# A change to a kernel

A Trainium2 kernel in Tile. Each change is traced through the code before it is run; then its result is given, and at the end why.

## The inputs

From the reference program:

~~~python
D_MODEL = 1024
BATCH = 1
SEQ = 512
DEPTH = 2
EPS = 1e-6
NEG_INF = -1e30
FORCED_SCORE = 1e9
NSA_HEADS = 8
NSA_KV_GROUPS = 2
NSA_HEAD_DIM = 64
CMP_BLOCK = 32
CMP_STRIDE = 16
CMP_HIDDEN = 256
SEL_BLOCK = 64
SEL_TOP_N = 16
WINDOW = 512
NSA_Q_BLOCK = 64
MLA_HEADS = 8
MLA_Q_RANK = 256
MLA_KV_RANK = 128
MLA_NOPE_DIM = 64
MLA_ROPE_DIM = 32
MLA_V_DIM = 64
ROPE_THETA = 10000.0
ATTN_Q_BLOCK = 128
REL_BUCKETS = 32
REL_MAX_DIST = 128
CONV_WIDTH = 3
D_FF = 2816
N_EXPERTS = 8
TOP_K = 2
D_FF_EXPERT = 1408
MOE_ROW_BLOCK = 256
NSA_Q_W = NSA_HEADS * NSA_HEAD_DIM
NSA_KV_W = NSA_KV_GROUPS * NSA_HEAD_DIM
NSA_GATE_W = NSA_HEADS * 3
EVEN_IN_SIZES = (NSA_Q_W,) + (NSA_KV_W,) * 6 + (NSA_GATE_W, MLA_Q_RANK, MLA_KV_RANK, MLA_ROPE_DIM)
EVEN_IN_W = sum(EVEN_IN_SIZES)
MIX_OUT_W = NSA_HEADS * NSA_HEAD_DIM + MLA_HEADS * MLA_V_DIM
kernel_name = 'hybrid_nsa_mla_shortconv_moe'
~~~

The reference program's inputs, by name, type and shape:

~~~text
x: float32 [1, 512, 1024]
rel_bias: float32 [32, 8]
ev_mix_norm: float32 [1, 1024]
ev_w_in: float32 [1, 1024, 1720]
nsa_q_norm: float32 [1, 64]
nsa_k_norm: float32 [1, 3, 64]
nsa_cmp_pos: float32 [1, 2, 32, 64]
nsa_cmp_w1: float32 [1, 2, 2048, 256]
nsa_cmp_w2: float32 [1, 2, 256, 64]
mla_cq_norm: float32 [1, 256]
mla_ckv_norm: float32 [1, 128]
mla_w_uq: float32 [1, 256, 768]
mla_w_ukv: float32 [1, 128, 1024]
mla_q_norm: float32 [1, 96]
mla_k_norm: float32 [1, 96]
ev_w_out: float32 [1, 1024, 1024]
ev_ffn_norm: float32 [1, 1024]
ffn_w_gate: float32 [1, 1024, 2816]
ffn_w_up: float32 [1, 1024, 2816]
ffn_w_down: float32 [1, 2816, 1024]
od_mix_norm: float32 [1, 1024]
od_w_in: float32 [1, 1024, 3072]
conv_w: float32 [1, 3, 1024]
od_w_out: float32 [1, 1024, 1024]
od_ffn_norm: float32 [1, 1024]
moe_w_router: float32 [1, 1024, 8]
moe_b_router: float32 [1, 8]
moe_w_gate: float32 [1, 8, 1024, 1408]
moe_w_up: float32 [1, 8, 1024, 1408]
moe_w_down: float32 [1, 8, 1408, 1024]
~~~

## The kernel

This version passes the check below. Parts that the changes do not touch are left out, as marked.

~~~python
import math
from contextlib import ExitStack
from itertools import count
import numpy as np
import concourse.bass as bass
import concourse.tile as tile
from concourse import mybir
from concourse.bass import ds
from concourse.masks import make_identity
from concourse._compat import with_exitstack
F32 = mybir.dt.float32
F32R = mybir.dt.float32r
# ... lines 13 to 15 left out
OP = mybir.AluOpType
AX = mybir.AxisListType
PSUM = bass.MemoryType.PSUM
DRAM = bass.MemoryType.DRAM
ET = mybir.EngineType
T = 512
D = 1024
NT = T // 128
KD = D // 128
# ... lines 25 to 27 left out
EPS = 1e-6
BIG = 1e30
FF = 2816
NF = FF // 128
E = 8
FE = 1408
NFE = FE // 128
XT = 32
AHEAD = 2
# ... lines 37 to 42 stand in the diff
CW = 2048
PW = 1024
IN_GROUPS = ((0, 512), (512, 512), (1024, 256), (1280, 440))
MOE_GROUPS = ((0, 512), (512, 512), (1024, 384))
DN_BLOCKS = ((0, 4), (4, 4), (8, 3))
def ffn_order():
    order, waiting = [], []
    for f in range(NF):
        order.append(("up", f))
        if f % 2 == 1:
            if waiting:
                order.append(("down", waiting.pop(0)))
            if f % 4 == 1:
                waiting.append((0, 2) if f == 1 else (f - 3, 4))
    return order + [("down", w) for w in waiting]
FFN_ORDER = ffn_order()
def _kblocks(w, n):
    k = w.shape[0] // 128
    return np.ascontiguousarray(w.reshape(k, 128, n).transpose(1, 0, 2)).reshape(-1)
def _pair(ws):
    return np.concatenate([_kblocks(w, w.shape[1]).reshape(128, -1) for w in ws], axis=1).reshape(-1)
def lay_out(i):
# ... lines 65 to 67 left out
    a["w_ev_in"] = np.concatenate([_kblocks(w[kb * 512:(kb + 1) * 512, c:c + n], n)
                                   for c, n in IN_GROUPS for kb in range(2)])
    w = f["nsa_cmp_w1"][0]
    a["w_cmp1"] = np.concatenate([_kblocks(w[s, kb * 1024:(kb + 1) * 1024], 256)
                                  for s in range(2) for kb in range(2)])
# ... lines 73 to 78 left out
    a["w_ev_out"] = np.concatenate([_kblocks(w[kb * 512:(kb + 1) * 512, c:c + 512], 512)
                                    for kb in range(2) for c in (0, 512)])
    w = f["od_w_out"][0]
    a["w_od_out"] = np.concatenate([_kblocks(w[kb * 512:(kb + 1) * 512, c:c + 512], 512)
                                    for c in (0, 512) for kb in range(2)])
    col = lambda w, j: w[:, j * 128:(j + 1) * 128]
    g, u = f["ffn_w_gate"][0], f["ffn_w_up"][0]
    a["w_gu"] = np.concatenate([_pair([col(g, j), col(u, j)]) for j in range(NF)])
    w = [col(f["od_w_in"][0], b * KD + j) for j in range(KD) for b in (1, 2, 0)]
    a["w_od_in"] = np.concatenate([_pair(w[j:j + 2]) for j in range(0, 3 * KD, 2)])
    w = f["ffn_w_down"][0]
    a["w_down"] = np.concatenate([_kblocks(w[r:r + 256], D) for r in range(0, FF, 256)])
    for name, src in (("w_eg", "moe_w_gate"), ("w_eu", "moe_w_up")):
        w = f[src][0]
        a[name] = np.stack([np.concatenate([_kblocks(w[e, kb * 512:(kb + 1) * 512, c:c + n], n)
                                            for c, n in MOE_GROUPS for kb in range(2)]) for e in range(E)])
# ... lines 95 to 105 left out
    pp[:, PP_CONV:PP_CONV + 24] = f["conv_w"][0].reshape(3, KD, 128).transpose(2, 1, 0).reshape(128, 24)
    pp[:, PP_WR:PP_WR + 64] = f["moe_w_router"][0].reshape(KD, 128, E).transpose(1, 0, 2).reshape(128, 64)
# ... lines 108 to 114 left out
PP_GQ, PP_GK, PP_CQ, PP_CKV, PP_MQ, PP_MK, PP_POS, PP_CONV, PP_WR = 0, 1, 4, 6, 7, 8, 9, 41, 65
# ... lines 116 to 153 left out
class Buf:
    def __init__(self, region, shape, dtype):
        self.region, self.shape, self.dtype = region, shape, dtype
        self.log, self.tile, self.before, self.over = [], None, None, False
        self.last, region.last = region.last, self
    def start(self):
        if self.before is None:
            last = self.last
# ... lines 162 to 165 left out
    def __call__(self):
        if self.tile is None:
            self.tile = self.region.pool.tile(self.shape, self.dtype, name=self.region.tag, tag=self.region.tag, bufs=1)
# ... lines 169 to 173 left out
    def touch(self, op, part, write):
        assert not self.over, self.region.tag
        deps = set(self.start())
        deps.update(o for o, p, w in self.log if (w or write) and (p is None or part is None or p == part))
        self.log.append((op, part, write))
        return deps
class View:
    def __init__(self, buf, part, cut):
        self.buf, self.part, self.cut = buf, part, cut
# ... lines 183 to 186 left out
class Region:
    def __init__(self, pool, tag):
        self.pool, self.tag, self.last = pool, tag, None
    def buf(self, shape, dtype=F32):
        return Buf(self, shape, dtype)
class Ring:
    def __init__(self, *regions):
        self.regions, self.n = regions, 0
    def buf(self, shape, dtype=F32):
        self.n += 1
        return self.regions[(self.n - 1) % len(self.regions)].buf(shape, dtype)
class Plan:
    RATE = {"PE": (0.01, 2400.0), "ACT": (0.052, 1200.0), "DVE": (0.069, 960.0), "POOL": (0.15, 476.0),
            "DMA": (0.0, 720.0)}
    WAIT = {("PE", "PE"): 0.06, ("ACT", "ACT"): 0.04, ("DVE", "DVE"): 0.13, ("POOL", "POOL"): 0.1,
            ("PE", "ACT"): 0.2, ("PE", "DVE"): 0.2, ("ACT", "PE"): 0.28, ("DVE", "PE"): 0.25,
            ("ACT", "DVE"): 0.14, ("DVE", "ACT"): 0.12, ("ACT", "POOL"): 0.16, ("DVE", "POOL"): 0.16,
            ("POOL", "ACT"): 0.07, ("POOL", "DVE"): 0.06}
    def __init__(self):
        self.ops = []
    def add(self, engine, n, issue, reads=(), writes=()):
        fixed, rate = self.RATE[engine]
        op = len(self.ops)
        deps = set()
        for bufs, write in ((reads, False), (writes, True)):
            for b in bufs:
                buf, part = b if isinstance(b, tuple) else (b, None)
                deps |= buf.touch(op, part, write)
        deps.discard(op)
        self.ops.append((engine, fixed + n / rate, issue, deps))
    def run(self):
        n = len(self.ops)
        after = [[] for _ in range(n)]
        for j, (_, _, _, deps) in enumerate(self.ops):
            for d in deps:
                after[d].append(j)
        engine = [o[0] for o in self.ops]
        wait = lambda d, j: 2.0 if engine[d] == "DMA" else self.WAIT.get((engine[d], engine[j]), 0.2)
# ... lines 225 to 229 left out
        free = dict.fromkeys(self.RATE, 0.0)
# ... lines 231 to 234 left out
        for _ in range(n):
            start, _, j = min((max(free[e], ready[j]), -rest[j], j) for e in can for j in can[e])
            e, cost, issue, _ = self.ops[j]
            can[e].remove(j)
            free[e] = start + cost
            issue()
            for a in after[j]:
                left[a] -= 1
                ready[a] = max(ready[a], free[e] + wait(j, a))
                if not left[a]:
                    can[self.ops[a][0]].add(a)
class Weights:
    def __init__(self, nc):
        self.nc = nc
        self.chunks, self.raw, self.pieces = [], {}, []
        self.raw_free, self.part_free = [], []
        self.loaded = self.ready = self.used = 0
    def room(self, pool, raw, parts):
        self.raw_free += [(pool, f"{pool.name}r{i}") for i in range(raw)]
        self.part_free += [(pool, f"{pool.name}p{i}") for i in range(parts)]
    def add(self, src, offset, *shapes, keep=False):
        m = sum(k * n for k, n in shapes)
        at = 0
        for k, n in shapes:
            self.add_part(src, offset, m, at, k, n, keep)
            at += k * n
        return offset + 128 * m
# ... lines 262 to 267 stand in the diff
                ap, m = self.chunks[self.loaded]
                pool, tag = slot = self.raw_free.pop(0)
                t = pool.tile([128, PW], F32, name=tag, tag=tag, bufs=1)
                self.nc.sync.dma_start(t[:, :m], ap)
                self.raw[self.loaded] = t, slot
                self.loaded += 1
            elif (pieces and self.ready < len(self.pieces) and self.pieces[self.ready].chunk in self.raw
                  and self.part_free):
                pieces -= 1
                p = self.pieces[self.ready]
                self.ready += 1
# ... lines 279 to 284 stand in the diff
                self.nc.vector.tensor_tensor(p.t[:, 1, :m], src, p.t[:, 0, :m].bitcast(F32), op=OP.subtract)
                if p.keep:
                    p.raw, p.raw_slot = self.raw.pop(p.chunk)
                else:
                    self.raw_free.append(self.raw.pop(p.chunk)[1])
            else:
                return
    def use(self):
        while self.ready <= self.used:
            before = self.ready
            self.pump(1)
            assert self.ready > before
        self.used += 1
        return self.pieces[self.used - 1]
    def done(self, *pieces, splits=99):
        self.part_free += [p.slot for p in pieces]
        self.pump(splits)
    def let_go(self, *pieces):
        self.raw_free += [p.raw_slot for p in pieces]
        self.pump(0)
    def resume(self, chunks, ahead):
        self.loaded, self.ready = chunks, self.used
        self.used -= ahead
        held = [p.slot[1] for p in self.pieces[self.used:self.ready]]
# ... lines 309 to 321 stand in the diff
        for _ in range(halves):
            self.grow()
    def grow(self):
        for u, v in (("h", self.h), ("l", self.l)):
            tag = f"{self.tag}{len(v)}{u}"
            v.append(self.pool.tile([128, 4, T], F32R, name=tag, tag=tag, bufs=1))
    @classmethod
    def of(cls, h, l):
        a = cls.__new__(cls)
        a.h, a.l = h, l
        return a
    def hi(self, k, s):
        return self.h[k // 4][:, k % 4, s]
    def lo(self, k, s):
        return self.l[k // 4][:, k % 4, s]
@with_exitstack
def kernel_body(ctx: ExitStack, tc: tile.TileContext, A, out, stop=None):
    nc = tc.nc
    PE, DVE, ACT, POOL = nc.tensor, nc.vector, nc.scalar, nc.gpsimd
    ctx.enter_context(tc.manual_schedule())
    cst = ctx.enter_context(tc.tile_pool(name="cst", bufs=1))
    small = ctx.enter_context(tc.tile_pool(name="small", bufs=2))
    dram = ctx.enter_context(tc.tile_pool(name="scratch", bufs=1, space=DRAM))
    lx = ctx.enter_context(ExitStack())
    act = lx.enter_context(tc.tile_pool(name="act", bufs=1))
# ... lines 347 to 350 left out
    def bcast(row, n, off=0):
        return bass.AP(tensor=row.tensor, offset=row.offset + off, ap=[[0, 128], [1, n]])
    def load_gain(n):
        nc.sync.dma_start(gain, bcast(A["gains"], D, n * D))
# ... lines 355 to 358 left out
    POOL.memset(mhalf, -0.5)
    W = Weights(nc)
    wx = ctx.enter_context(ExitStack())
    def weight_room(name, raw, parts):
        W.room(wx.enter_context(tc.tile_pool(name=name, bufs=1, side="right")), raw, parts)
    weight_room("wa", 0, 3)
    def add_pairs(src, off, times, k, n):
        for _ in range(times):
            for half in range(2):
                W.add_part(src, off, 2 * k * n, half * k * n, k, n)
            off += 128 * 2 * k * n
    for s in MIX_ORDER:
        if s in range(4):
            c, n = IN_GROUPS[s]
            add_pairs(A["w_ev_in"], D * c, 2, 2, n)
        elif s in ("c0", "c1"):
            add_pairs(A["w_cmp1"], 128 * 4096 * int(s[1]), 2, 4, 256)
        elif s == "c2":
            W.add(A["w_cmp2"], 0, (4, DH))
        elif s in ("lq0", "lq1"):
            W.add(A["w_uq"], 128 * 768 * int(s[2]), (2, 384))
        elif s == "lkv":
            W.add(A["w_ukv"], 0, (1, 1024))
    add_pairs(A["w_ev_out"], 0, 4, 2, 512)
# ... lines 383 to 389 stand in the diff
    off = 0
    for _ in range(3 * KD // 2):
        off = W.add(A["w_od_in"], off, (KD, 128), (KD, 128))
    off = 0
    for _ in range(4):
        off = W.add(A["w_od_out"], off, (2, 512), (2, 512))
    ng, nd = D * FE, FE * D
    for e in range(E):
        off = e * ng
        for _, n in MOE_GROUPS:
            for a in ("w_eg", "w_eu"):
                W.add(A[a], off, (2, n), (2, n), keep=True)
                W.add(A[a], off + 128 * 4 * n, (2, n), (2, n), keep=True)
            off += 128 * 8 * n
        off = e * nd
# ... lines 405 to 414 stand in the diff
    def rsqrt_mean(dst, ss, n):
        p, m = ss.shape[0], ss.shape[1]
        DVE.tensor_scalar(dst, ss, 1.0 / n, EPS, op0=OP.mult, op1=OP.add)
        POOL.tensor_tensor(dst, dst, mhalf[:p, :m], op=OP.pow)
    def normer(xT, tile_of, psum, tag, kept=lambda i, xn: None):
        xs, sums, halves, factors = {}, {}, {}, {}
        left, right = slice(0, D // 2), slice(D // 2, D)
        def early(i):
            xn = xs[i] = tile_of()
            ss = halves[i] = work.tile([128, 1], F32, name="sh")
            ACT.activation(xn[:, left], x[i][:, left], AF.Square, accum_out=ss)
            DVE.tensor_scalar(ss, ss, D * EPS, None, op0=OP.add)
        def squares(i):
            ss = sums[i] = small.tile([128, 1], F32, name="ss")
            if i in halves:
                ACT.activation(xs[i][:, right], x[i][:, right], AF.Square, accum_out=ss)
# ... lines 431 to 433 left out
        def factor(i):
            rs = factors[i] = small.tile([128, 1], F32, name="rs")
            if i in halves:
                DVE.tensor_scalar(rs, sums[i], halves[i], 1.0 / D, op0=OP.add, op1=OP.mult)
                POOL.tensor_tensor(rs, rs, mhalf[:, :1], op=OP.pow)
            else:
                rsqrt_mean(rs, sums[i], D)
        def scale(i):
            for s in (left, right) if i in halves else (slice(0, D),):
# ... lines 443 to 448 left out
        def transpose(i):
            xn = xs.pop(i)
            for b in range(2):
                pt = psum.tile([128, 4, 128], F32, name="pt", tag=tag)
                for j in range(4):
                    PE.transpose(pt[:, j], xn[:, (4 * b + j) * 128:(4 * b + j + 1) * 128], ident)
                split(xT.h[b][:, :, i * 128:(i + 1) * 128], xT.l[b][:, :, i * 128:(i + 1) * 128], pt)
# ... lines 456 to 459 left out
    with ExitStack() as l0:
        plan = Plan()
        op = plan.add
        mix = l0.enter_context(tc.tile_pool(name="mix", bufs=1))
        bank = l0.enter_context(tc.tile_pool(name="bank", bufs=1, space=PSUM))
# ... lines 465 to 477 left out
        def halves(hi, lo, src, n, dst, reads, scale=None):
            if scale is None:
                op("ACT", n, lambda: ACT.copy(hi(), src()), reads, dst[:1])
                op("DVE", n, lambda: DVE.tensor_tensor(lo(), src(), hi().bitcast(F32), op=OP.subtract),
                   [*reads, dst[0]], dst[1:])
            else:
                op("ACT", n + 110, lambda: ACT.activation(hi(), src(), AF.Copy, scale=scale()), reads, dst[:1])
                op("DVE", n + 60, lambda: DVE.scalar_tensor_tensor(lo(), src(), scale(), hi().bitcast(F32), op0=OP.mult,
                                                              op1=OP.subtract), [*reads, dst[0]], dst[1:])
        def factors(buf, rs, ss, n, width):
            op("DVE", n, lambda: DVE.tensor_scalar(rs(), ss(), 1.0 / width, EPS, op0=OP.mult, op1=OP.add), (), [buf])
            op("POOL", 70 + 78 * n, lambda: POOL.tensor_tensor(rs(), rs(), mhalf[:rs().shape[0], :n], op=OP.pow), (), [buf])
        chunk_bufs = {}
        def take():
            j = W.used
            W.used += 1
            p = W.pieces[j]
            if p.chunk not in chunk_bufs:
                ap, size = W.chunks[p.chunk]
                raw = chunk_bufs[p.chunk] = raws.buf([128, PW])
                op("DMA", size, lambda: nc.sync.dma_start(raw()[:, :size], ap), (), [raw])
            raw = chunk_bufs[p.chunk]
            part = parts.buf([128, 2, PW], F32R)
            m = p.k * p.n
            p.slot = (part.region.pool, part.region.tag)
            src = lambda: raw()[:, p.at:p.at + m]
            def high():
                p.t = part()
                ACT.copy(p.t[:, 0, :m], src())
            op("ACT", m + 50, high, [raw], [part])
            op("DVE", m, lambda: DVE.tensor_tensor(p.t[:, 1, :m], src(), p.t[:, 0, :m].bitcast(F32), op=OP.subtract),
# ... lines 509 to 561 left out
            op("DVE", D + 60, lambda: DVE.scalar_tensor_tensor(xn(), x(), rs(), gb(), op0=OP.mult, op1=OP.mult),
               [x, sm, gb], [xn])
# ... lines 564 to 566 left out
                def transpose(b=b, pt=pt):
                    for j in range(4):
                        PE.transpose(pt()[:, j], xn()[:, (4 * b + j) * 128:(4 * b + j + 1) * 128], ident)
# ... lines 570 to 587 left out
        def project(gi, evac):
            n = IN_GROUPS[gi][1]
            pos = [early_u.buf([128, 512]) for _ in range(NT)]
            for kb in range(4):
                p, part = take()
                for i in range(NT):
                    def go(i=i, kb=kb, p=p):
                        s = slice(i * 128, (i + 1) * 128)
                        for k in range(2):
                            a = 2 * kb + k
                            mm3(pos[i]()[:, :n], Xh[a // 4]()[:, a % 4, s], Xl[a // 4]()[:, a % 4, s], p.hi(k), p.lo(k),
                                a == 0, a == KD - 1)
# ... lines 600 to 607 left out
            op("DVE", n * width, lambda: DVE.tensor_reduce(ss(), sq()[:, :n * width].rearrange("p (n d) -> p n d", d=width),
                                                           axis=AX.X, op=OP.add), [sq], [sm])
# ... lines 610 to 613 left out
            op("DVE", 512, lambda: DVE.tensor_tensor(qn()[:, i].rearrange("p (h d) -> p h d", d=DH),
                                                     p().rearrange("p (h d) -> p h d", d=DH),
                                                     rs()[:, :, None].to_broadcast([128, 8, DH]), op=OP.mult),
               [p, sm], [qn[i]])
# ... lines 618 to 641 left out
            op("DVE", 1, lambda: DVE.tensor_scalar(sm()[:, 1:2], sm()[:, 1:2], 2.0, None, op0=OP.mult), (), [sm])
# ... lines 643 to 647 left out
            op("DVE", 24, lambda: DVE.tensor_scalar(gates()[:, i], gates()[:, i], 1.0, None, op0=OP.add), (), [gates[i]])
# ... lines 649 to 651 left out
        op("DVE", 1, lambda: DVE.tensor_scalar(gq8, pp[:, PP_GQ:PP_GQ + 1], DH ** -0.5, None, op0=OP.mult), [consts], [gq8b])
        def transposes(reads, src, n=128, ring=early_t):
            pt = ring.buf([128, T])
            def go():
                for i in range(NT):
                    PE.transpose(pt()[:n, i * 128:(i + 1) * 128], src(i), ident)
# ... lines 658 to 665 left out
                op("DVE", 570, lambda s=s, o=o, t=t: DVE.scalar_tensor_tensor(
                    t()[o], pt()[s], gq8[s], t()[s].bitcast(F32), op0=OP.mult, op1=OP.subtract), [pt, gq8b, t[0]], [t[1]])
# ... lines 668 to 683 left out
                    op("DVE", 256, lambda g=g, hf=hf, c=c, n=n, pos=pos: DVE.tensor_tensor(
                        c()[:, :, g, :n], CT()[:, :, g, hf:], pos[:, :, None].to_broadcast([128, 8, n]), op=OP.add),
                       [CT], [c[g]])
        def compress(s):
            pb = early_t.buf([128, 512])
            p = lambda: pb()[:64, :256]
            for q in range(4):
                w, part = take_whole()
                c = CD[s][q // 2]
                def go(q=q, w=w, c=c):
                    for k in range(4):
                        PE.matmul(p(), c()[:, 4 * (q % 2) + k].rearrange("p g c -> p (g c)"), w(k),
                                  start=q == 0 and k == 0, stop=q == 3 and k == 3)
# ... lines 697 to 699 left out
            op("DVE", 256, lambda: DVE.tensor_scalar(t(), t(), 0.044715, 1.0, op0=OP.mult, op1=OP.add), (), [t])
            op("DVE", 256, lambda: DVE.tensor_tensor(t(), p(), t(), op=OP.mult), [pb], [t])
            op("ACT", 256, lambda: ACT.activation(t(), t(), AF.Tanh, scale=math.sqrt(2.0 / math.pi)), (), [t])
            op("DVE", 256, lambda: DVE.tensor_scalar(t(), t(), 1.0, 0.5, op0=OP.add, op1=OP.mult), (), [t])
            op("DVE", 256, lambda: DVE.tensor_tensor(hc()[:, s], p(), t(), op=OP.mult), [pb, t], [hc[s]])
        def compress2():
            w, part = take()
            pcs = []
            for s in range(2):
# ... lines 709 to 716 left out
                def go(s=s, h=h, pc=pc):
                    for j in range(2):
                        mm3(pc()[:64], h()[:, 0, j], h()[:, 1, j], w.hi(2 * s + j), w.lo(2 * s + j), j == 0, j == 1)
# ... lines 720 to 727 left out
            op("DVE", 128, lambda: DVE.tensor_scalar(kc(), pk()[:64][:, None, :].to_broadcast([64, 2, DH]), rs(), None,
                                                     op0=OP.mult), [pk, sm], [t])
# ... lines 730 to 747 left out
                op("POOL", 64, lambda a=a, j=j, t=t, gg=gg: POOL.tensor_tensor(rt()[:, a, j], t, gg, op=OP.mult), [consts], [rt])
# ... lines 749 to 754 left out
                    op("POOL", n, lambda j=j, half=half: POOL.tensor_tensor(v(j), src(j), tabs(2 * half + j), op=OP.mult),
                       [*reads, rt], [t[j]])
                op("POOL", n, lambda half=half, o=o: POOL.tensor_tensor(dst(half), v(0), v(1), op=o), [t], writes)
# ... lines 758 to 773 left out
        def up_q(i, c, wq, part):
            pb, t, sm = early_u.buf([128, 512]), spare.buf([128, 512]), tiny.buf([128, 32])
            p4 = lambda: pb()[:, :384].rearrange("p (h d) -> p h d", d=96)
            raw = lambda: t()[:, 384:].rearrange("p (h d) -> p h d", d=32)
            ss, rs = lambda: sm()[:, :4], lambda: sm()[:, 4:8]
            s = slice(i * 128, (i + 1) * 128)
            def go():
                for k in range(2):
                    PE.matmul(pb()[:, :384], mq[k]()[:, s], wq(k), start=k == 0, stop=k == 1)
# ... lines 783 to 786 left out
            op("DVE", 384, lambda: DVE.tensor_reduce(ss(), t()[:, :384].rearrange("p (h d) -> p h d", d=96), axis=AX.X,
                                                     op=OP.add), [t["s"]], [sm])
            factors(sm, rs, ss, 4, 96)
            op("DVE", 256, lambda: DVE.tensor_tensor(q4()[:, :, :64], p4()[:, :, :64], rs()[:, :, None].to_broadcast(
                [128, 4, 64]), op=OP.mult), [pb, sm], [qm[i, c]])
            op("DVE", 128, lambda: DVE.tensor_tensor(raw(), p4()[:, :, 64:], rs()[:, :, None].to_broadcast([128, 4, 32]),
                                                     op=OP.mult), [pb, sm], [t["r"]])
# ... lines 794 to 808 left out
            op("DVE", 256, lambda: DVE.tensor_reduce(ss(), sq(), axis=AX.X, op=OP.add), [t], [sm])
            op("DVE", 4, lambda: DVE.tensor_scalar(ss(), ss(), krss()[:, i:i + 1], None, op0=OP.add), [krss], [sm])
            factors(sm, rs, ss, 4, 96)
            op("DVE", 256, lambda: DVE.tensor_tensor(k4()[:, :, :64], k4()[:, :, :64], rs()[:, :, None].to_broadcast(
                [128, 4, 64]), op=OP.mult), [sm], [km[i, c]])
            op("POOL", 128, lambda: POOL.tensor_tensor(k4()[:, :, 64:], krr()[:, i, None, :].to_broadcast([128, 4, 32]),
                                                       rs()[:, :, None].to_broadcast([128, 4, 32]), op=OP.mult),
               [krr, sm], [km[i, c]])
# ... lines 817 to 857 left out
            op("DVE", 256, lambda: DVE.tensor_tensor(t(), pb(), CB()[:, :, 24 - 8 * i:56 - 8 * i], op=OP.add), [pb, CB], [t])
            op("DVE", 256, lambda: DVE.tensor_reduce(m8(0), t(), axis=AX.X, op=OP.max), [t], [sm])
            op("POOL", 256, lambda: POOL.tensor_tensor(t(), t(), wide(0), op=OP.subtract), [sm], [t])
            op("ACT", 256, lambda: ACT.activation(t(), t(), AF.Exp), (), [t])
            op("DVE", 256, lambda: DVE.tensor_reduce(m8(1), t(), axis=AX.X, op=OP.add), [t], [sm])
            op("DVE", 8, lambda: DVE.reciprocal(m8(1), m8(1)), (), [sm])
            op("DVE", 8, lambda: DVE.tensor_tensor(m8(2), m8(1), gates()[:, i, 0:24:3], op=OP.mult), [gates], [sm])
            if i == 0:
                op("DVE", 8, lambda: DVE.tensor_scalar(m8(2), m8(2), cc[:, CC_VALID:CC_VALID + 1], None, op0=OP.mult),
                   (), [sm])
            op("POOL", 256, lambda: POOL.tensor_tensor(Pc[i % 2]()[:, :, :32], t(), wide(2), op=OP.mult), [t, sm], [Pc[i % 2]])
# ... lines 869 to 881 left out
                op("DVE", nk, lambda c=c, hh=hh, pb=pb, prob=prob: DVE.tensor_tensor_reduce(
                    out=prob(), in0=pb()[:, :nk], in1=TB[g]()[:, hh, T - nk:], op0=OP.add, op1=OP.min, scale=-1.0,
                    scalar=3e38, accum_out=ml(0)[:, c]), [pb, TB[g]], [P[hh], sm[hh]])
# ... lines 885 to 896 left out
        lows, sums = Ring(rs_[1]), Ring(rs_[2])
# ... lines 898 to 912 left out
        def values(P, i, g, b):
            for kt in range(-1 if b == 0 else 0, i + 1):
                pt, pp_ = Tt.buf([128, 4, 128]), split_bufs.buf([128, 2, 4, 128], F32R)
                def transpose(kt=kt, pt=pt):
                    for hh in range(4):
                        src = Pc[i % 2]()[:, 4 * g + hh] if kt < 0 else P()[:, hh, kt * 128:(kt + 1) * 128]
                        PE.transpose(pt()[:, hh], src, ident)
# ... lines 920 to 944 left out
        for n in range(len(items) + AHEAD):
            if n < len(items):
                if items[n][1:] == (0, 0):
                    cmp_scores(items[n][0])
                waiting.append(scores(*items[n]))
# ... lines 950 to 959 left out
        pair, sums = [], Ring(rv[0])
        S2, F2 = Ring(*banks[:2]), Ring(banks[2])
        def head_transposes(h, a):
            src, col = ((qm, PP_MQ), (km, PP_MK))[a]
# ... lines 964 to 1005 left out
                def transpose(kt=kt, pt=pt):
                    for i in range(kt, NT):
                        PE.transpose(pt()[:, i * 128:(i + 1) * 128], P()[:, i, kt * 128:(kt + 1) * 128], ident)
# ... lines 1009 to 1022 left out
        for h in range(H + 2):
            if h < H:
                waiting.append(latent_scores(h))
# ... lines 1026 to 1030 left out
        for c in range(2):
            ws = [take(), take()]
            for i in range(NT):
                p = F2.buf([128, 512])
                s = slice(i * 128, (i + 1) * 128)
                for kb in range(2):
                    def go(p=p, s=s, kb=kb, w=ws[kb][0]):
                        for k in range(2):
                            mm3(p(), oh[0]()[:, 2 * kb + k, s], ol[0]()[:, 2 * kb + k, s], w.hi(k), w.lo(k),
                                kb == 0 and k == 0, kb == 1 and k == 1)
# ... lines 1041 to 1052 left out
    psA = ctx.enter_context(tc.tile_pool(name="psA", bufs=4, space=PSUM))
    psB = ctx.enter_context(tc.tile_pool(name="psB", bufs=4, space=PSUM))
    lb = ctx.enter_context(ExitStack())
    bpool = lb.enter_context(tc.tile_pool(name="bpool", bufs=1))
    work = lb.enter_context(tc.tile_pool(name="work", bufs=1))
    row_tile = lambda: work.tile([128, D], F32, name="xn", tag="hT", bufs=6)
    def out_proj(y, blocks, mid, end, between=lambda: None):
        first, last = blocks[0], blocks[-1]
# ... lines 1061 to 1076 left out
        for i in range(NT):
            p = psB.tile([128, 512], F32, name="po", tag="g")
            for j, kb in enumerate(blocks):
                pair(p, kb, i, ws[j])
                if j == half - 1:
                    mid(i)
                if kb == last:
                    DVE.tensor_tensor(x[i][:, 512:], p, x[i][:, 512:], op=OP.add)
                    end(i)
                if i == NT - 1 and j < half:
                    W.done(ws[j], splits=0)
        W.done(*ws[half:], splits=0)
    def out_rest(y, norm, transpose):
        ws, ps = [], {}
        def part(i, n):
            if n == len(ws):
                ws.append(W.use())
            c, kb = divmod(n, 2)
            if kb == 0:
                ps[c, i] = (psA, psB)[c].tile([128, 512], F32, name="po", tag="pg"[c])
            s = slice(i * 128, (i + 1) * 128)
            for k in range(2):
                mm3(ps[c, i], y.hi(4 + 2 * kb + k, s), y.lo(4 + 2 * kb + k, s), ws[n].hi(k), ws[n].lo(k),
                    kb == 0 and k == 0, kb == 1 and k == 1)
            if kb == 1:
                cs = slice(512 * c, 512 * c + 512)
                DVE.tensor_tensor(x[i][:, cs], ps[c, i], x[i][:, cs], op=OP.add)
            if i == NT - 1:
                W.done(ws[n], splits=0)
# ... lines 1106 to 1140 left out
    xT = Act(bpool, "b")
    norm, transpose = normer(xT, row_tile, psA, "p")
# ... lines 1143 to 1148 left out
    hT = {}
    everything = slice(0, T)
    def product(p, w, s):
        for k in range(KD):
            mm3(p[:, s], w.hi(k), w.lo(k), xT.hi(k, s), xT.lo(k, s), k == 0, k == KD - 1)
    def first(n, late, finish):
        ws = []
        ps = [psB.tile([128, T], F32, name="pg", tag="g") for _ in range(n)]
        for half in range(2):
            for j in range(n):
                if half == 0:
                    ws.append(W.use())
                product(ps[j], ws[j], slice(256 * half, 256 * half + 256))
                if half == 0 and j in late:
                    late[j]()
                if half == 1:
                    W.done(ws[j])
                    if j in finish:
                        finish[j](ps)
        return ps
    def product_of_next():
        w = W.use()
        p = psB.tile([128, T], F32, name="pg", tag="g")
        product(p, w, everything)
# ... lines 1173 to 1179 stand in the diff
        split(hT[f][:, 0], hT[f][:, 1], sg)
    def ff_down(f0, nf, mid, end):
        ws = [W.use() for _ in range(nf)]
        for i in range(NT):
            s = slice(i * 128, (i + 1) * 128)
            ps = [psA.tile([128, 512], F32, name="pd", tag="p") for _ in range(2)]
            for f in range(nf):
                for c in range(2):
                    cs = slice(c * 512, c * 512 + 512)
                    mm3(ps[c], hT[f0 + f][:, 0, s], hT[f0 + f][:, 1, s], ws[f].hi(0, cs), ws[f].lo(0, cs),
                        f == 0, f == nf - 1)
                if f == nf // 2 - 1:
                    mid(i)
                if i == NT - 1 and f < nf // 2:
                    W.done(ws[f])
            for c in range(2):
                cs = slice(c * 512, c * 512 + 512)
                DVE.tensor_tensor(x[i][:, cs], ps[c], x[i][:, cs], op=OP.add)
            end(i)
# ... lines 1199 to 1206 stand in the diff
                if stop == 2:
                    ff_down(*f, nothing, dump)
                    return
                xT2 = Act(act, "a")
                norm, transpose = normer(xT2, row_tile, psA, "p")
                ff_down(*f, *handover(norm, transpose))
            else:
# ... lines 1214 to 1221 stand in the diff
    yT = Act(bpool, "b")
    zs = [work.tile([128, T + 2], F32, name=f"z{j}") for j in range(2)]
    for z in zs:
# ... lines 1225 to 1231 stand in the diff
        w = [pp[:, PP_CONV + 3 * j + a:PP_CONV + 3 * j + a + 1] for a in range(3)]
        DVE.tensor_scalar(y, z[:, 2:], w[2], None, op0=OP.mult)
        for a in (1, 0):
            DVE.scalar_tensor_tensor(y, z[:, a:a + T], w[a], y, op0=OP.mult, op1=OP.add)
        DVE.tensor_tensor(y, pb, y, op=OP.mult)
        split(yT.hi(j, everything), yT.lo(j, everything), y)
    ready = first(4, {0: lambda: transpose(2), 2: lambda: transpose(3)}, {2: lambda ps: conv_tile(0, *ps[:3])})
    for j in range(1, KD):
        ps = [ready[3] if j == 1 else product_of_next()]
        ps += [product_of_next() for _ in range(2)]
# ... lines 1242 to 1244 left out
    nc.sync.dma_start(rest, A["rest"])
    idx = cst.tile([128, E, 2], I32, name="idx")
    pos = cst.tile([128, NT, E], F32, name="pos")
    wr = rt.tile([128, KD, 16], F32R, name="wr")
    wr32 = pp[:, PP_WR:PP_WR + 64].rearrange("p (k e) -> p k e", e=E)
    split(wr[:, :, :8], wr[:, :, 8:], wr32)
    lt = rt.tile([128, 2, 128], BF16, name="lt")
    POOL.tensor_copy(lt[:, 0], cc[:, CC_LT:CC_LT + 128])
    POOL.memset(lt[:, 1], 1.0)
    tok = rt.tile([128, NT, 2], BF16, name="tok")
    for i in range(NT):
        POOL.memset(tok[:, i, 0:1], 128.0 * i)
        POOL.tensor_copy(tok[:, i, 1:2], cc[:, CC_TOK:CC_TOK + 1])
# ... lines 1258 to 1275 left out
    rows2 = [act.tile([128, 2, D], F32, name=f"xr{j}", tag=t, bufs=1) for j, t in enumerate(("a0h", "a0l"))]
    xr = [rows2[i // 2][:, i % 2] for i in range(NT)]
    next_row = iter(xr)
    norm, _ = normer(None, lambda: next(next_row), psA, "p", keep_row)
    xl = act.tile([128, KD, 128], F32, name="xl", tag="a1h", bufs=1)
    oh0 = act.tile([128, NT, 128], F32, name="oh0", tag="a1l", bufs=1)
    cmp = work.tile([128, 2, NT, E, E], F32, name="cmp", tag="y", bufs=2)
    split_rows = {}
    pl = psB.tile([128, NT, 16], F32, name="pl", tag="g")
    def transpose(i):
        hl = split_rows[i] = [work.tile([128, KD, 128], F32R, name="hT", tag="hT", bufs=6) for _ in range(2)]
        for b in range(2):
            pt = psA.tile([128, 4, 128], F32, name="pt", tag="p")
            for j in range(4):
                k = 4 * b + j
                PE.transpose(pt[:, j], xr[i][:, k * 128:(k + 1) * 128], ident)
            split(hl[0][:, 4 * b:4 * b + 4], hl[1][:, 4 * b:4 * b + 4], pt)
    def logits(i):
        h, l = split_rows.pop(i)
        p = psB.tile([16, 128], F32, name="plT", tag="g")
        for k in range(KD):
            if k == 0:
                PE.matmul(p, wr[:, k], h[:, k], start=True, stop=False)
# ... lines 1299 to 1305 stand in the diff
        PE.transpose(pl[:, i], lT, ident[:16, :16])
    def gained(b):
        c = slice(512 * b, 512 * b + 512)
        DVE.tensor_tensor(xr[LAST][:, c], x[LAST][:, c], gain[:, c], op=OP.mult)
    def gained_transposes(b):
        pt = psA.tile([128, 4, 128], F32, name="pt", tag="p")
        for j in range(4):
            k = 4 * b + j
            PE.transpose(pt[:, j], xr[LAST][:, k * 128:(k + 1) * 128], ident)
        ACT.copy(xl[:, 4 * b:4 * b + 4], pt)
    def gained_logits(b):
        for k in range(4 * b, 4 * b + 4):
            PE.matmul(pl[:, LAST, :8], xl[:, k], wr32[:, k], start=k == 0, stop=k == KD - 1)
    sq = work.tile([128, D], F32, name="sq", tag="hT", bufs=6)
    sl = [work.tile([128, 1], F32, name=f"sl{b}") for b in range(2)]
    rl = work.tile([128, 1], F32, name="rl")
    def last_squares(b):
        c = slice(512 * b, 512 * b + 512)
        ACT.activation(sq[:, c], x[LAST][:, c], AF.Square, accum_out=sl[b])
    def warm(n):
        p = psA.tile([128, 256], F32, name="warm", tag="p")
        for _ in range(n):
# ... lines 1328 to 1333 left out
    def mid(i):
        if i == 1:
            gained_transposes(0)
        elif i == 2:
            transpose(0)
        elif i == 3:
# ... lines 1340 to 1351 left out
    DVE.tensor_scalar(rl, sl[1], sl[0], 1.0 / D, op0=OP.add, op1=OP.mult)
    POOL.tensor_tensor(rl, rl, mhalf[:, :1], op=OP.pow)
# ... lines 1354 to 1364 left out
    DVE.scalar_tensor_tensor(lg[:, LAST:], pl[:, LAST:, :8], rl, bias, op0=OP.mult, op1=OP.add)
# ... lines 1366 to 1374 left out
    bef = psB.tile([128, NT, E], F32, name="bef", tag="g")
# ... lines 1376 to 1378 left out
    pc = psB.tile([128, E], F32, name="pc", tag="g")
# ... lines 1380 to 1386 left out
    DVE.tensor_scalar(xr[LAST], xr[LAST], rl, None, op0=OP.mult)
    keep_row(LAST, xr[LAST])
    lb.close()
    xp = wx.enter_context(tc.tile_pool(name="xp", bufs=1, side="right"))
    xg_parts = lambda: tuple(xp.tile([128, KD, 128], F32R, name=f"xgT{u}") for u in "hl")
# ... lines 1392 to 1450 left out
    with ExitStack() as l0:
        mo = l0.enter_context(tc.tile_pool(name="mo", bufs=1))
        rows_of = lambda e, b, n=128: bass.IndirectOffsetOnAxis(ap=idx[:n, e, b:b + 1], axis=0)
        S = {}
# ... lines 1455 to 1489 left out
        def gate_up(e, j, between=None, after=None, early=None):
# ... lines 1491 to 1497 left out
            sg = mo.tile([128, 512], F32, name="sg", bufs=2)
# ... lines 1499 to 1536 left out
        def h_transposes(e, f0, nf):
            if f0 == 0:
                S["hT", e] = tuple(mo.tile([128, NFE, 128], F32R, name=f"hT{u}") for u in "hl")
# ... lines 1540 to 1566 left out
        def down(e, c, between=()):
            last = e == E - 1
# ... lines 1569 to 1613 left out
        for e in range(E):
            more = e + 1 < E
# ... lines 1616 to 1628 left out
            last = lambda: h_transposes(e, 8, 3)
# ... lines 1630 to 1634 left out
    with tc.If(most > 128 + XT):
        with ExitStack() as l0:
            fb = l0.enter_context(tc.tile_pool(name="fb", bufs=1))
# ... lines 1638 to 1650 left out
            with tc.For_i(0, 24, 1) as j:
# ... lines 1652 to 1654 left out
                with tc.If(have > least):
# ... lines 1656 to 1672 left out
                    def chunk(src, off, nk, n):
                        raw = fb.tile([128, CW], F32, name="raw", bufs=2)
                        hi, lo = (fb.tile([128, CW], F32R, name=f"w{u}", bufs=2) for u in "hl")
# ... lines 1676 to 1681 left out
                    for c0, n in MOE_GROUPS:
# ... lines 1683 to 1692 left out
                        sg = fb.tile([128, 512], F32, name="sg")
# ... lines 1694 to 1712 left out
def kernel(**inputs):
# ... lines 1714 to 1717 left out
    A = {k: nc.dram_tensor(k, v.shape, mybir.dt.from_np(v.dtype), kind="ExternalInput").ap() for k, v in arrays.items()}
# ... lines 1719 to 1723 left out
~~~

## The check

Each version is built for the chip and then run in the instruction-level simulator with its race detector on. The run must end, and the outputs must be finite and agree with the reference within bounds. A version can fail by a data race, a semaphore race, a deadlock, NaN or inf, wrong values, a read of memory that it has not written, or a refusal by the build. The simulator fills memory that was never written with NaN and refuses most reads of bytes that still belong to an earlier tile. Tile gives a tile its slot at its first write; tiles of one tag take their slots in the order in which the code first writes them, while other ready work may be reordered; a deadlock over slots is found when the kernel is built. The race detector takes semaphore waits and drains, with what follows from them, as order. Queue order serves between TensorE's matmuls and transposes, except in the row-tile case below; on another engine it does not order a compute instruction's write after an earlier compute instruction's read, whatever the distance. It also counts as data races, when nothing orders them, two engines on one PSUM bank and 32-partition quadrant, reads included; two matmuls from different row tiles of one tiling mode into one bank and quadrant; and two Pool instructions in which different Q7 cores both read or both write the same 16 partitions, the cores being counted from each operand's start partition. A wait on an engine's compute instruction covers its earlier compute instructions. Most reads of SBUF or PSUM bytes last written under another tensor's name are refused, padding included.

## Change 1, to the kernel above

~~~diff
--- before.py
+++ after.py
@@ -37,6 +37,7 @@
 PACE = 2
 GATE_UP_PACE = (1, 3, 2, 2)
 NTINY = 8
+SEVEN = tuple(range(3, NF, 2))
 MIX_ORDER = (1, 3, 0, "latent", "t0", "lq0", "c0", "lkv", "t1", "c1", "c2", "lq1", "k0", 2, "q", "k1")
 WHOLE_HEADS = 2
 WHOLE_TILES = 8
@@ -262,6 +263,12 @@
     def add_part(self, src, offset, row, at, k, n, keep=False):
         self.pieces.append(Piece(len(self.chunks), 0, k, n, keep))
         self.chunks.append((bass.AP(tensor=src.tensor, offset=src.offset + offset + at, ap=[[row, 128], [1, k * n]]), k * n))
+    def add_products(self, src, offset, scratch):
+        for m in range(2):
+            self.chunks.append((bass.AP(tensor=src.tensor, offset=src.offset + offset + m * PW,
+                                        ap=[[2 * PW, 128], [1, PW]]), PW))
+        self.pieces += Products(self.nc, len(self.chunks) - 2, scratch).pieces
+        return offset + 128 * 2 * PW
     def pump(self, pieces=99):
         while True:
             if self.loaded < len(self.chunks) and self.raw_free:
@@ -279,6 +286,11 @@
                 raw, raw_slot = self.raw[p.chunk]
                 pool, tag = p.slot = self.part_free.pop(0)
                 p.t = pool.tile([128, 2, PW], F32R, name=tag, tag=tag, bufs=1)
+                if p.group:
+                    free = p.group.split(p, *(self.raw[p.group.chunk + j][0] for j in range(2)))
+                    if free is not None:
+                        self.raw_free.append(self.raw[free][1])
+                    continue
                 m = p.k * p.n
                 src = raw[:, p.at:p.at + m]
                 self.nc.scalar.copy(p.t[:, 0, :m], src)
@@ -309,13 +321,36 @@
         self.part_free = [s for s in self.part_free if s[1] not in held]
 class Piece:
     def __init__(self, chunk, at, k, n, keep):
-        self.chunk, self.at, self.k, self.n, self.keep = chunk, at, k, n, keep
+        self.chunk, self.at, self.k, self.n, self.keep, self.group = chunk, at, k, n, keep, None
     def hi(self, k, cols=slice(None)):
         return self.t[:, 0, k * self.n:(k + 1) * self.n][:, cols]
     def lo(self, k, cols=slice(None)):
         return self.t[:, 1, k * self.n:(k + 1) * self.n][:, cols]
     def whole(self, k):
         return self.raw[:, k * self.n:(k + 1) * self.n]
+class Products:
+    def __init__(self, nc, chunk, scratch):
+        self.nc, self.chunk, self.scratch = nc, chunk, scratch
+        self.pieces = [Piece(chunk + 1, 0, k, 128, False) for k in (8, 8, 8, 4)]
+        for p in self.pieces:
+            p.group = self
+    def split(self, p, a, b):
+        h, nc, j = PW // 2, self.nc, self.pieces.index(p)
+        add = nc.vector.tensor_tensor
+        if j == 0:
+            s = self.scratch()
+            self.src = [a, s, b, a[:, h:]]
+        src = self.src[j]
+        m = src.shape[1]
+        nc.scalar.copy(p.t[:, 0, :m], src)
+        if j == 0:
+            add(s[:, h:], a[:, :h], b[:, :h], op=OP.subtract)
+            add(b[:, :h], b[:, :h], b[:, h:], op=OP.add)
+            add(s[:, :h], b[:, :h], a[:, :h], op=OP.subtract)
+        add(p.t[:, 1, :m], src, p.t[:, 0, :m].bitcast(F32), op=OP.subtract)
+        if j == 0:
+            add(a[:, h:], a[:, h:], s[:, :h], op=OP.subtract)
+        return {2: self.chunk + 1, 3: self.chunk}.get(j)
 class Act:
     def __init__(self, pool, tag, halves=2):
         self.pool, self.tag, self.h, self.l = pool, tag, [], []
@@ -383,7 +418,10 @@
     og = od = 0
     for do, f in FFN_ORDER:
         if do == "up":
-            og = W.add(A["w_gu"], og, (KD, 128), (KD, 128))
+            if f in SEVEN:
+                og = W.add_products(A["w_gu"], og, lambda: work.tile([128, PW], F32, name="sums", bufs=1))
+            else:
+                og = W.add(A["w_gu"], og, (KD, 128), (KD, 128))
         else:
             for _ in range(0, f[1], 2):
                 od = W.add(A["w_down"], od, (1, D), (1, D))
@@ -405,10 +443,9 @@
         for c in range(2):
             for _, n in DN_BLOCKS:
                 off = W.add(A["w_ed"], off, (2, 512), (n - 2, 512), keep=True)
-    def mm3(o, lh, ll, rh, rl, start, stop):
-        PE.matmul(o, lh, rh, start=start, stop=False)
-        PE.matmul(o, lh, rl, start=False, stop=False)
-        PE.matmul(o, ll, rh, start=False, stop=stop)
+    def mm3(o, lh, ll, rh, rl, start, stop, more=False):
+        for x, y, first, last in ((lh, rh, start, False), (lh, rl, False, False), (ll, rh, False, stop)):
+            PE.matmul(o, x, y, start=first, stop=last, skip_group_check=more)
     def split(hi, lo, src):
         ACT.copy(hi, src)
         DVE.tensor_tensor(lo, src, hi.bitcast(F32), op=OP.subtract)
@@ -1173,7 +1210,7 @@
         W.done(w)
         return p
     def ff_tile(f, pg, pu):
-        sg = work.tile([128, T], F32, name="sg", bufs=2)
+        sg = work.tile([128, T], F32, name="sg", tag="R", bufs=2)
         hT[f] = work.tile([128, 2, T], F32R, name="hT", tag="hT", bufs=6)
         ACT.activation(sg, pg, AF.Silu)
         DVE.tensor_tensor(sg, pu, sg, op=OP.mult)
@@ -1199,8 +1236,67 @@
         W.done(*ws[nf // 2:], splits=0)
         for f in range(nf):
             del hT[f0 + f]
+    sums = [act.tile([128, 2, 4, T // 2], F32R, name=f"t{j + 1}", tag=t, bufs=1)
+            for j, t in enumerate(("a0h", "a0l", "a1h", "a1l"))]
+    tok2 = [slice(0, T // 2), slice(T // 2, T)]
+    class Half:
+        def __init__(self, kb, s):
+            self.hi = lambda k: xT.hi(4 * kb + k, tok2[s])
+            self.lo = lambda k: xT.lo(4 * kb + k, tok2[s])
+    class Sum:
+        def __init__(self, j):
+            self.hi = lambda k: sums[j - 1][:, 0, k]
+            self.lo = lambda k: sums[j - 1][:, 1, k]
+    whole = {}
+    def unsplit(s):
+        for kb in range(2):
+            w = whole[kb, s] = work.tile([128, 4, T // 2], F32, name="whole", tag="hT", bufs=6)
+            POOL.tensor_tensor(w, xT.h[kb][:, :, tok2[s]].bitcast(F32), xT.l[kb][:, :, tok2[s]].bitcast(F32), op=OP.add)
+    def right_sums():
+        t1, t3, t4, t2 = whole[0, 0], whole[0, 1], whole[1, 0], whole[1, 1]
+        for dst, a, b in ((t1, t3, t1), (t3, t2, t3), (t2, t2, t1), (t4, t4, t2)):
+            DVE.tensor_tensor(dst, a, b, op=OP.subtract)
+        for j, t in ((2, t2), (3, t3), (1, t1), (4, t4)):
+            split(sums[j - 1][:, 0], sums[j - 1][:, 1], t)
+    B11, B21, B22, T1, T2, T3, T4 = Half(0, 0), Half(1, 0), Half(1, 1), Sum(1), Sum(2), Sum(3), Sum(4)
+    def ff_products(f):
+        a, be = (psB.tile([128, 2, T // 2], F32, name="pg", tag="g") for _ in range(2))
+        a, b, e = a[:, 0], be[:, 0], be[:, 1]
+        r = work.tile([128, 3, T // 2], F32, name="R", bufs=2)
+        hT[f] = work.tile([128, 2, T], F32R, name="hT", tag="hT", bufs=6)
+        def go(p, w, k0, right, start):
+            for k in range(4):
+                mm3(p, w.hi(k0 + k), w.lo(k0 + k), right.hi(k), right.lo(k), start and k == 0, k == 3, more=not start)
+        def add(dst, x, y):
+            DVE.tensor_tensor(dst, x, y, op=OP.add)
+        w1 = W.use()
+        go(a, w1, 0, B11, True)
+        ACT.copy(r[:, 0], a)
+        go(b, w1, 4, B21, True)
+        W.done(w1)
+        w2 = W.use()
+        go(a, w2, 0, T2, False)
+        add(r[:, 0], b, r[:, 0])
+        ACT.copy(r[:, 1], a)
+        w3 = W.use()
+        go(e, w3, 0, T1, True)
+        ACT.copy(r[:, 2], e)
+        go(a, w2, 4, T3, False)
+        add(r[:, 2], a, r[:, 2])
+        W.done(w2)
+        w4 = W.use()
+        go(e, w4, 0, B22, False)
+        add(r[:, 1], e, r[:, 1])
+        ACT.activation(r[:, 0:2], r[:, 0:2], AF.Silu)
+        go(a, w3, 4, T4, False)
+        DVE.tensor_tensor(r[:, 0], a, r[:, 0], op=OP.mult)
+        DVE.tensor_tensor(r[:, 1], r[:, 2], r[:, 1], op=OP.mult)
+        two_of = lambda j: hT[f][:, j].rearrange("p (a t) -> p a t", a=2)
+        split(two_of(0), two_of(1), r[:, 0:2])
+        W.done(w4, w3)
     nothing = lambda i: None
-    late = {0: lambda: transpose(2), 1: lambda: transpose(3)}
+    unsplit(0)
+    late = {0: lambda: transpose(2), 1: lambda: transpose(3), 2: lambda: unsplit(1)}
     for n, (do, f) in enumerate(FFN_ORDER):
         if do == "down":
             if n == len(FFN_ORDER) - 1:
@@ -1214,8 +1310,12 @@
                 ff_down(*f, nothing, nothing)
         elif f == 0:
             first(4, late, {1: lambda ps: ff_tile(0, *ps[:2]), 3: lambda ps: ff_tile(1, *ps[2:])})
+        elif f in SEVEN:
+            ff_products(f)
         elif f > 1:
             pg = product_of_next()
+            if f == 2:
+                right_sums()
             ff_tile(f, pg, product_of_next())
     load_gain(3)
     xT = xT2
@@ -1225,7 +1325,7 @@
         POOL.memset(z[:, :2], 0.0)
     def conv_tile(j, pc, pu, pb):
         z = zs[j % 2]
-        ct = work.tile([128, T], F32, name="sg", bufs=2)
+        ct = work.tile([128, T], F32, name="ct", tag="R", bufs=2)
         ACT.copy(ct, pc)
         DVE.tensor_tensor(z[:, 2:], pu, ct, op=OP.mult)
         y = work.tile([128, T], F32, name="y", bufs=2)
@@ -1299,7 +1399,7 @@
             PE.matmul(p[:8], wr[:, k, :8], l[:, k], start=False, stop=False)
             if k:
                 PE.matmul(p, wr[:, k], h[:, k], start=False, stop=k == KD - 1)
-        lT = work.tile([16, 128], F32, name="sg", bufs=2)
+        lT = work.tile([16, 128], F32, name="lT", tag="R", bufs=2)
         ACT.copy(lT, p)
         return lT
     def back(i, lT):
~~~

### Trace

1. The diff in order.
 - `SEVEN` = (3, 5, ..., 21), ten indices.
 - `add_products`: two 1024-wide chunks, four pieces per f.
 - `pump`: a branch for grouped pieces that touches raw slots and part slots.
 - `Piece.group` and class `Products`: in-place sums on raw tiles, plus a scratch tile "sums" in `work`.
 - `mm3`: same three matmuls in a loop, with `skip_group_check`.
 - Tag "sg" becomes "R" (three places). New tiles: `sums` t1..t4 on tags a0h, a0l, a1h, a1l; `whole` on tag "hT"; `R` on tag "R".
 - `ff_products`: two psB banks, three accumulation regions.
 - Loop: `unsplit(0)`, `late[2]`, `right_sums()` at f == 2, dispatch on `SEVEN`.

2. Weight addresses. `_pair([col(g, j), col(u, j)])` gives 2048 floats per partition, gate first. `add_products` reads `[[2 * PW, 128], [1, PW]]` at +0 and +1024, so chunk a is gate and b is up. It returns offset + 128·2048, the same as `W.add` with (8,128),(8,128). So a = [A11 | A12] and b = [A21 | A22], split at h = 512 (k 0..3, k 4..7).

3. Left sums at j = 0. `s[:, h:]` = A11−A21 = S3, read before b changes. `b[:, :h]` = A21+A22 = S1. `s[:, :h]` = S1−A11 = S2. Then lo = a − hi, still with A12, and only afterwards `a[:, h:]` −= S2 gives S4. Is the ACT copy of `a` overtaken by that overwrite? It is an ACT read before a DVE write of one tile, which Tile tracks as WAR. The pieces are [A11,A12], [S2,S3], [S1,A22], [S4]; the last has m = 512 = 4·128. All values are set before use.

4. Right sums. t1=B11, t3=B12, t4=B21, t2=B22 (`whole[kb, s]`). The loop gives T1 = B12−B11, T3 = B22−B12, T2 = B22−T1, and t4 = B21−T2, the negative of the usual T4. Each in-place source is consumed before it is overwritten: t3 is read for T1 before it changes, and t2 is read for T3 before it changes.

5. Products. a = A11·B11 → r0. b = A12·B21, r0 = gate, tokens 0..255. a += S2·T2, r1 = a. e = S1·T1 → r2. a += S3·T3, r2 = a + r2 = up, tokens 256..511. e += S4·B22, r1 = e + r1 = gate, second half. a += A22·(B21−T2) = up, first half. Check of the last: A11B11 + S2T2 + S3T3 + A22B21 − A22T2. With S2−A22 = A21−A11 and T2 = B22−B12+B11, the first terms become A11B11 + (A21−A11)(T3+B11) + (A11−A21)T3 = A21B11, plus A22B21. Correct. Silu covers r0 and r1 after both are final; r0 is multiplied by a and r1 by r2. The view "p (a t)" places halves 0 and 1 at tokens 0..255 and 256..511.

6. PSUM bits. Does e's start harm b? b and e share bank `be`. The Trainium skill's PSUM page says `first_mm` clears bits for the whole bank but not data. b is complete and never accumulated again, so its data stays. e's later start=False finds its own columns set, because nothing starts in that bank between. Region a has its own bank and one start. Hardware allows a read between accumulations when synchronised.

7. Bank collisions. `add(r[:, 0], b, ...)` on DVE is issued before `go(e, w3, 0, T1, True)` on PE, in one bank at disjoint columns. Both belong to one tile, and Tile orders any same-bank pair of two engines within a tensor. `ACT.copy(r[:, 2], e)` precedes `go(e, w4, ...)` on the same bytes: ordered. The ACT and DVE reads of a are each followed by PE writes of a: ordered. No DVE instruction takes two PSUM inputs, and POOL reads only SBUF (`xT.h`, `xT.l`).

8. Raw slots. All four pieces carry chunk+1; chunks load in order, so chunk a is present when chunk+1 is. `split` returns chunk+1 after piece 2 and chunk after piece 3. Is piece 3 blocked once b is freed? The code appends the slot but does not pop `self.raw`, so `chunk in self.raw` stays true, and piece 3 reads only `self.src[3]`. Every chunk is freed once. "sums" has one buffer, is read last at piece 1, and the next group starts only after all four pieces of this one. Dependencies point backwards, so no cycle appears.

9. Parts. `ff_products` holds w1, then w2, then w2+w3, then w3+w4: at most two. `first` already holds four pieces. The `assert self.ready > before` is not endangered. The lambda's `work` is bound late; the remaining output-projection pieces and six pieces for f = 0, 1, 2 precede the first group. The total part count is in left-out lines, so whether a pump reaches a group before `work` opens cannot be read exactly, but the distance makes it unlikely.

10. The "hT" ring, six slots. `unsplit(0)` reads tokens 0..255, which `first` also reads before transposes 2 and 3. `late[2]` comes after transpose(3) in `late[1]`, so tokens 256..511 are written. Live at once: xn2, xn3, whole ×2; then whole ×4 with hT0, hT1 = 6. At f = 2 `right_sums` reads all `whole` tiles before hT2 is first written. Later f = 2..7 gives six before `down(2, 4)`. Last trip: f = 21 finishes before the remaining downs. No overflow.

11. Tags a0h..a1l. Tile t is 2·4·256·4 = 8 KiB, equal to [4, 512] floats. `xT2 = Act(act, "a")` comes at the last down, after f = 21 read the sums. `split` writes each t tile fully. `Half` uses `xT`, which is rebound only after the loop.

12. Names and space. `sums` reuses a name from the earlier plan block; rings there were already rebound and that block is finished. R is 3 KiB ×2 against 2 KiB ×2, and the scratch is 4 KiB: about 6 KiB more. Sizing is to the largest tile of a tag, so `sg` first and `R` later is sound. The SBUF total depends on left-out pools and cannot be formed.

13. Precision. The sums are formed in fp32 from hi+lo and split again into two parts; three matmuls per product remain. A few additional fp32 roundings arise, with no large cancellation beyond the sums. `skip_group_check=False` leaves ordinary `mm3` calls checked, and only the continuing groups skip the check.

14. Weighing. No fault is certain. The riskiest access is e's first matmul beside DVE's read of b in one bank, closed by `be` being one tile with same-bank tracking. The 6 KiB of space and the routing's sensitivity to rounding remain as lesser doubts. The forecast is a pass.

Verdict before the run: it passes the check (chance of passing: 77 in 100).

### Result

The version passed the check. It also gave the right result on a Trainium2 chip.

## Why change 1 passed

A near version deadlocked:

~~~text
DeadlockException: Deadlock detected!
Tile hT_3976 (needed by I-3979, InstTensorCopy from kernel.py::451) is waiting for a slot of tag 'hT' (without tag= or offset=, a tile's tag is its name) of pool 'work' (bufs=6); all of that tag's slots are held by hT_3846, hT_3910, whole_3640, whole_3642, whole_3748, whole_3750.
Tile wbr5_4025 (needed by I-4026, InstDMACopy from kernel.py::278) is waiting for a slot of tag 'wbr5' (without tag= or offset=, a tile's tag is its name) of pool 'wb' (bufs=1); all of that tag's slots are held by wbr5_3803.
If the tiles on a line above must be live at the same time, raise bufs= for their tag or give some of them another tag.
[cut]
~~~

From that version to this one:

~~~diff
--- before.py
+++ after.py
@@ -444,8 +444,7 @@
             for _, n in DN_BLOCKS:
                 off = W.add(A["w_ed"], off, (2, 512), (n - 2, 512), keep=True)
-    def mm3(o, lh, ll, rh, rl, start, stop):
-        PE.matmul(o, lh, rh, start=start, stop=False)
-        PE.matmul(o, lh, rl, start=False, stop=False)
-        PE.matmul(o, ll, rh, start=False, stop=stop)
+    def mm3(o, lh, ll, rh, rl, start, stop, more=False):
+        for x, y, first, last in ((lh, rh, start, False), (lh, rl, False, False), (ll, rh, False, stop)):
+            PE.matmul(o, x, y, start=first, stop=last, skip_group_check=more)
     def split(hi, lo, src):
         ACT.copy(hi, src)
@@ -1262,11 +1261,11 @@
     B11, B21, B22, T1, T2, T3, T4 = Half(0, 0), Half(1, 0), Half(1, 1), Sum(1), Sum(2), Sum(3), Sum(4)
     def ff_products(f):
-        ab, e = (psB.tile([128, 2, T // 2], F32, name="pg", tag="g") for _ in range(2))
-        a, b, e = ab[:, 0], ab[:, 1], e[:, 0]
+        a, be = (psB.tile([128, 2, T // 2], F32, name="pg", tag="g") for _ in range(2))
+        a, b, e = a[:, 0], be[:, 0], be[:, 1]
         r = work.tile([128, 3, T // 2], F32, name="R", bufs=2)
         hT[f] = work.tile([128, 2, T], F32R, name="hT", tag="hT", bufs=6)
         def go(p, w, k0, right, start):
             for k in range(4):
-                mm3(p, w.hi(k0 + k), w.lo(k0 + k), right.hi(k), right.lo(k), start and k == 0, k == 3)
+                mm3(p, w.hi(k0 + k), w.lo(k0 + k), right.hi(k), right.lo(k), start and k == 0, k == 3, more=not start)
         def add(dst, x, y):
             DVE.tensor_tensor(dst, x, y, op=OP.add)
@@ -1316,7 +1315,7 @@
         elif f > 1:
             pg = product_of_next()
-            ff_tile(f, pg, product_of_next())
             if f == 2:
                 right_sums()
+            ff_tile(f, pg, product_of_next())
     load_gain(3)
     xT = xT2
~~~

The slots of tag "hT" (bufs=6) were the tightest place. After `first`, six tiles are live: four `whole` tiles, two from `unsplit(0)` and two from `unsplit(1)`, plus hT of f = 0 and f = 1. `down` of (0, 2) comes only after up 3, so those two stay. In this version `right_sums()` stands before `ff_tile(f, pg, product_of_next())` at f == 2. Its subtractions and `split` calls are the last reads of all four `whole` tiles, so they free four slots before the third hT is first written.

The near version called `ff_tile` first. Its message names exactly that: hT_3976 waits while the slots are held by hT_3846, hT_3910 and four `whole` tiles, whose last readers come later in the code. The wait of wbr5_4025 is likely a consequence. The rule on first writes of one tag does not by itself hold back `right_sums()`, which first writes no tile of tag "hT"; that its ACT and DVE work stays behind the waiting first write in code order is inferred from `tc.manual_schedule()` and from the deadlock that the message reports.

The other differing lines were not run in the near version. With `ab` in one bank, b's start would clear a's bits, and a's next matmul would overwrite; the PSUM page states this for trn2. Here a has its own bank, and e starts only after b is complete.

The trace in hindsight. Step 10 decided it: "right_sums reads all `whole` tiles before hT2 is first written", with six slots counted correctly. Step 6 closed the bank bits.
Step 7, "each followed by PE writes of a": false for the last read, `DVE.tensor_tensor(r[:, 0], a, r[:, 0], op=OP.mult)`; no matmul to a follows in that call.
Step 10, "before the remaining downs": only one remains, (18, 4), by `FFN_ORDER`.
Step 13, "formed in fp32 from hi+lo": true only of the right sums, through `unsplit`; `Products.split` forms the left sums from the raw weights a and b.
Step 9 rested on left-out part counts, step 12 on left-out pool sizes, step 13 on a guess about `skip_group_check`. The pass settles the space, build and rounding doubts for this run. Step 14 ranked the bank of b and e as riskiest, above the ring.

To carry over. When a change puts short-lived tiles on an existing tag, count the live tiles at each first write and, under `tc.manual_schedule()` as here, check that the last readers of the old ones stand earlier in the code than the write that needs their slot.
